# A change to a kernel

A Trainium2 kernel in Tile for eight cores. Each change is traced through the code before it is run; then its result is given, and at the end why.

## The inputs

From the reference program:

~~~python
D_MODEL = 1024
BATCH = 1
SEQ = 512
DEPTH = 1
HEAD_DIM = 64
GDN_HEADS = 6
GDN_CONV = 4
GDN_CHUNK = 64
GDN_WIDTH = GDN_HEADS * HEAD_DIM
NSA_HEADS = 6
NSA_KV_HEADS = 2
NSA_GROUP = NSA_HEADS // NSA_KV_HEADS
NSA_WIDTH = NSA_HEADS * HEAD_DIM
NSA_KV_WIDTH = NSA_KV_HEADS * HEAD_DIM
CMP_LEN = 32
CMP_STRIDE = 16
CMP_HIDDEN = 256
SEL_BLOCK = 64
SEL_TOPK = 16
WINDOW = 512
Q_BLOCK = 128
FORCED_SCORE = 1e4
POOL_WINDOWS = (2, 4, 8, 16)
POOL_GROUP_DIM = 64
POOL_WIDTH = 4 * POOL_GROUP_DIM
D_MIX = GDN_WIDTH + NSA_WIDTH + POOL_WIDTH
IN_SPLITS = (3 * GDN_WIDTH, GDN_WIDTH, GDN_HEADS, GDN_HEADS, NSA_WIDTH, 6 * NSA_KV_WIDTH, 3 * NSA_HEADS, POOL_WIDTH)
D_IN = 3 * GDN_WIDTH + GDN_WIDTH + GDN_HEADS + GDN_HEADS + NSA_WIDTH + 6 * NSA_KV_WIDTH + 3 * NSA_HEADS + POOL_WIDTH
D_FF = 4 * D_MODEL
EPS = 1e-6
kernel_name = "hymba_gdn_nsa_pool_hybrid"
~~~

The reference program's inputs, by name, type and shape, before any split over the cores:

~~~text
x: bfloat16 [1, 512, 1024]
norm_mix: bfloat16 [1, 1024]
w_in: bfloat16 [1, 1024, 2974]
conv_w: bfloat16 [1, 4, 1152]
a_log: bfloat16 [1, 6]
dt_bias: bfloat16 [1, 6]
gdn_norm: bfloat16 [1, 64]
nsa_q_norm: bfloat16 [1, 64]
nsa_k_norm: bfloat16 [1, 3, 64]
cmp_pos: bfloat16 [1, 2, 32, 64]
cmp_w1: bfloat16 [1, 2, 2048, 256]
cmp_w2: bfloat16 [1, 2, 256, 64]
pool_w: bfloat16 [1, 4, 64, 64]
pool_scale: bfloat16 [1, 256]
w_out: bfloat16 [1, 1024, 1024]
norm_ffn: bfloat16 [1, 1024]
w_ffn1: bfloat16 [1, 1024, 4096]
w_ffn2: bfloat16 [1, 4096, 1024]
~~~

## The kernel

This version passes the check below. Parts that the changes do not touch are left out, as marked.

~~~python
import numpy as np
import ml_dtypes
from concourse import mybir
import concourse.bass as bass
AX = ("core_a", "core_b", "hbm")
RG = [list(range(8))]
BF = mybir.dt.bfloat16
F16 = mybir.dt.float16
F32 = mybir.dt.float32
AF = mybir.ActivationFunctionType
OP = mybir.AluOpType
AL = mybir.AxisListType
NEG = -1.0e30
NTAB = 576 + 320 + 128 + 512 + 264 + 128
def input_shard_spec():
    return {"w_ffn1": (None, None, AX), "w_ffn2": (None, AX, None)}
def _tables():
    p = np.arange(128)
    b = ml_dtypes.bfloat16
    cb = np.zeros((128, 256), np.float32)
    cb[:, 0:128] = np.eye(128)
    cb[:, 128:256] = (p[:, None] // 64 == p[None, :] // 64)
# ... lines 23 to 63 left out
def kernel(tc, ins, outs):
    nc = tc.nc
    V, S, G, T = nc.vector, nc.scalar, nc.gpsimd, nc.tensor
# ... lines 67 to 70 left out
    sp = nc.sync
    pid = sp.partition_id()
    import contextlib
    with contextlib.ExitStack() as st:
        sb = st.enter_context(tc.sbuf_pool(name="sb", bufs=1))
# ... lines 76 to 78 left out
        def PA(shape, dt=F32, nm="a"):
            return pa.tile(shape, dt, name=nm, tag="a")
        def PB(shape, dt=F32, nm="b"):
            return pb.tile(shape, dt, name=nm, tag="b")
        def act(o, i, f, **k):
            return S.activation(out=o, in_=i, func=f, **k)
        pin = tc.keep_in_program_order
        def warm(rhs, n, K=128):
            wz = PB([128, 512], F32, "wz")
            for i in range(n):
                T.matmul(wz[0:K, 0:rhs.shape[-1]], lhsT=ident[0:K, 0:K], rhs=rhs, start=True, stop=True)
        S.preload_act_table_set("natural_log_exp_and_others")
        xin = sb.tile([128, 4, 1024], BF, name="xin", tag="TG1")
        xr = ins["x"].rearrange("o (t p) d -> p (o t) d", p=128)
        cb = sb.tile([128, 256], BF, name="cb")
        nrow = sb.tile([8, 128], BF, name="nrow")
        sp.dma_start(out=xin[:, 0, :], in_=xr[:, 0, :])
        sp.dma_start(out=cb[:], in_=cb_d[:, :])
        sp.dma_start(out=nrow[:], in_=ins["norm_mix"].rearrange("o (k p) -> (o k) p", p=128))
        for t in range(1, 4):
            sp.dma_start(out=xin[:, t, :], in_=xr[:, t, :])
        ident = cb[:, 0:128]
        bones = cb[:, 128:256]
        win = ins["w_in"]
        wt = sb.tile([128, 3, 8, 128], BF, name="wt", tag="TG7")
# ... lines 104 to 111 left out
        wv = win[0].rearrange("(k p) c -> p k c", p=128)
        sp.dma_start(out=wt[:, 0], in_=wv[:, :, bass.ds(off0, 128)])
        sp.dma_start(out=wt[:, 1, :, 0:64], in_=wv[:, :, bass.ds(l0, 64)])
        sp.dma_start(out=wt[:, 1, :, 64:128], in_=wv[:, :, bass.ds(l1, 64)])
        sp.dma_start(out=wt[:, 2], in_=wv[:, :, bass.ds(offg, 128)])
        vrow = sb.tile([64, 128], BF, name="vrow")
        V.memset(vrow[:], 0.0)
# ... lines 119 to 125 left out
        tab = sb.tile([128, NTAB], BF, name="tab")
        sp.dma_start(out=tab[:], in_=tab_d[bass.ds(pid, 1)].rearrange("o p c -> (o p) c"))
        mk = tab[:, 0:576]
        ch = tab[0:64, 576:896].bitcast(F16).rearrange("p (a b) -> p a b", b=64)
# ... lines 130 to 133 left out
        ab = sb.tile([64, 2, 6], BF, name="ab")
        sp.dma_start(out=ab[:, 0, :], in_=ins["a_log"][0:1, :].to_broadcast([64, 6]))
        sp.dma_start(out=ab[:, 1, :], in_=ins["dt_bias"][0:1, :].to_broadcast([64, 6]))
        prow = sb.tile([64, 128], BF, name="prow")
        sp.dma_start(out=prow[:].rearrange("p (a d) -> p a d", a=2),
                     in_=ins["cmp_pos"].rearrange("o k i d -> (o k i) d").unsqueeze(1).to_broadcast([64, 2, 64]))
        xo = sb.tile([64, 1024], BF, name="xo")
        sp.dma_start(out=xo[:], in_=ins["x"][0, bass.ds(pid * 64, 64), :])
        w2t = sb.tile([128, 2, 2, 64], BF, name="w2t")
        sp.dma_start(out=w2t[:].rearrange("p c k d -> p (c k) d"), in_=ins["cmp_w2"][0].rearrange("c (k p) d -> p (c k) d", p=128))
        pw = sb.tile([128, 2, 128], BF, name="pw")
        G.memset(pw[:], 0.0)
        for hf in range(2):
            sp.dma_start(out=pw[64 * hf:64 * hf + 64, :, 64 * hf:64 * hf + 64],
                         in_=ins["pool_w"][0, hf:4:2].rearrange("g c d -> c g d"))
        w1t = sb.tile([128, 2, 16, 256], BF, name="w1t", tag="TG4")
        wo = sb.tile([128, 8, 1024], BF, name="wo", tag="TG5")
        def load_w1(c):
            for j in range(2):
                pin(sp.dma_start(out=w1t[64 * j:64 * j + 64, c],
                                 in_=ins["cmp_w1"][0, c, 1024 * j:1024 * j + 1024].rearrange("(i d) h -> d i h", d=64)))
        eps = sb.tile([128, 1], F32, name="eps")
        V.memset(eps[:], 1e-6)
        def rstd_small(o, ss, n, p=128):
            t_ = wk.tile([128, 16], F32, name="rs_t")
            w_ = o.shape[-1]
            act(t_[0:p, 0:w_], ss, AF.Ln, scale=1.0 / n, bias=eps[0:p, :])
            act(o, t_[0:p, 0:w_], AF.Exp, scale=-0.5)
        def sigm(o, i, p, shape, nm, e=None):
            act(o, i, AF.Exp, scale=-1.0)
            (e or V).tensor_scalar(out=o, in0=o, scalar1=1e18, scalar2=None, op0=OP.min)
            act(o, o, AF.Ln, bias=1.0)
            act(o, o, AF.Exp, scale=-1.0)
        ss = sb.tile([128, 4], F32, name="ss")
        rs = sb.tile([128, 4], F32, name="rs")
        hT = sb.tile([128, 8, 512], BF, name="hT", tag="TG2")
        ncol = sb.tile([128, 8], F32, name="ncol")
        vcol = sb.tile([128, 64], F32, name="vcol")
        for t in range(4):
            jk = wk.tile([128, 1024], BF, name="jk")
            if t % 2 == 0:
                act(jk[:], xin[:, t, :], AF.Square, accum_out=ss[:, t:t + 1])
            else:
                V.scalar_tensor_tensor(out=jk[:], in0=xin[:, t, :], scalar=1.0, in1=xin[:, t, :],
                                       op0=OP.mult, op1=OP.mult, accum_out=ss[:, t:t + 1])
            rstd_small(rs[:, t:t + 1], ss[:, t:t + 1], 1024)
            hh = wk.tile([128, 1024], BF, name="hh")
            V.tensor_scalar(out=hh[:], in0=xin[:, t, :], scalar1=rs[:, t:t + 1], scalar2=None, op0=OP.mult)
            if t == 0:
                ps = PA([128, 8], BF, "ncps")
                T.transpose(ps[:], nrow[:], ident[0:8, 0:8])
                V.tensor_copy(out=ncol[:], in_=ps[:])
            ps = PA([128, 8, 128], BF, "hps")
            for k in range(8):
                T.transpose(ps[:, k, :], hh[:, 128 * k:128 * k + 128], ident)
            S.copy(out=hT[:, 0:4, 128 * t:128 * t + 128], in_=ps[:, 0:4, :])
            V.tensor_copy(out=hT[:, 4:8, 128 * t:128 * t + 128], in_=ps[:, 4:8, :])
        for t in range(3):
            for k in range(8):
                (G if k % 3 == 2 else V).tensor_scalar(out=wt[:, t, k, :], in0=wt[:, t, k, :], scalar1=ncol[:, k:k + 1],
                                                   scalar2=1.0, op0=OP.mult, op1=OP.mult)
        ps = PB([128, 64], BF, "vcps")
        pin(T.transpose(ps[:, 0:64], vrow[:], ident[0:64, 0:64]))
        pin(V.tensor_copy(out=vcol[:], in_=ps[:]))
        sA = sb.tile([128, 8, 2, 67], BF, name="sA", tag="TG9")
        V.memset(sA[:, 0, :, 0:3], 0.0)
        for t in range(2):
            ps = PA([128, 8, 64], F32, "ip")
            for k in range(8):
                T.matmul(ps[:], lhsT=wt[:, t, k, :], rhs=hT[:, k, :], start=(k == 0), stop=(k == 7))
            S.copy(out=sA[:, :, t, 3:67], in_=ps[:])
            V.tensor_copy(out=sA[:, 1:8, t, 0:3], in_=ps[:, 0:7, 61:64])
        dg = sb.tile([128, 36, 128], BF, name="dg", tag="TG3")
        for i in (3, 4, 5, 0, 1, 2, 6, 7, 8):
            for k in range(4):
                j = 9 * k + i
                if k == 3:
                    act(dg[:, j, :], ident, AF.Copy, scale=vcol[:, 18 + j:19 + j])
                else:
                    (G if i >= 6 or (k == 2 and i < 3) else V).tensor_scalar(out=dg[:, j, :], in0=ident, scalar1=vcol[:, 18 + j:19 + j],
                                                    scalar2=1.0, op0=OP.mult, op1=OP.mult)
        A = sb.tile([128, 8, 2, 67], BF, name="A")
        with tc.collective(replica_groups=RG, shared_outs=[A[:]], sems=1) as cc:
            inc = cc.remote_dma_broadcast_einops(A[:], sA[:], remote_sem=cc.sems[0], rearrange="R p S t f -> S p R t f")
            cc.wait_inc(cc.sems[0], inc, acquire=[A[:]])
        gt = sb.tile([1, 2], BF, name="gt")
        pin(sp.dma_start(out=gt[:, 0:1], in_=A[0:1, 0, 0, 0:1]))
        load_w1(0)
        psg = PB([128, 512], F32, "ipg")
        for k in range(8):
            T.matmul(psg[:], lhsT=wt[:, 2, k, :], rhs=hT[:, k, :], start=(k == 0), stop=(k == 7))
        sq = sb.tile([128, 512], BF, name="ksq")
        act(sq[:], psg[:], AF.Square)
        pss = PB([128, 512], F32, "kss")
        T.matmul(pss[:], lhsT=bones, rhs=sq[:], start=True, stop=True)
        kl = sb.tile([128, 512], F32, name="kl", tag="TG13")
        act(kl[:], pss[:], AF.Ln, scale=1.0 / 64, bias=eps[:])
        kr = sb.tile([128, 512], F32, name="kr", tag="TG14")
        act(kr[:], kl[:], AF.Exp, scale=pc[:, 128:129])
        sB = sb.tile([128, 512], BF, name="sB")
        V.tensor_tensor(out=sB[:], in0=psg[:], in1=kr[:], op=OP.mult)
        B8 = sb.tile([128, 8, 512], BF, name="B8")
        with tc.collective(replica_groups=RG, shared_outs=[B8[:]], sems=1) as cc:
            inc = cc.remote_dma_broadcast_einops(B8[:], sB[:], remote_sem=cc.sems[0], repeat="R p f -> S p R f")
            cc.wait_inc(cc.sems[0], inc, acquire=[B8[:]])
        pin(sp.dma_start(out=gt[:, 1:2], in_=B8[0:1, 0, 0:1]))
        load_w1(1)
        for i in range(4):
            pin(sp.dma_start(out=wo[:, 2 * i:2 * i + 2], in_=ins["w_out"][0, 256 * i:256 * i + 256].rearrange("(k p) d -> p k d", p=128)))
        f1 = sb.tile([128, 8, 512], BF, name="f1", tag="TG1")
        for i in range(2):
            pin(sp.dma_start(out=f1[:, 4 * i:4 * i + 4], in_=ins["w_ffn1"][0, 512 * i:512 * i + 512].rearrange("(k p) d -> p k d", p=128)))
        f2 = sb.tile([128, 4, 1024], BF, name="f2", tag="TG2")
        for i in range(2):
            pin(sp.dma_start(out=f2[:, 2 * i:2 * i + 2], in_=ins["w_ffn2"][0, 256 * i:256 * i + 256].rearrange("(k p) d -> p k d", p=128)))
        def tile_of(i):
            return (i, 0) if i < 8 else (0, 1)
        def bch(ap):
            return ap.unsqueeze(2).to_broadcast([64, 6, 64])
        def bcm(ap, n=6):
            return ap.unsqueeze(1).to_broadcast([64, n, 64])
        bgp = PA([64, 128], BF, "bgp")
        T.transpose(bgp[:], A[:, 7, 1, 3:67], ident)
        qkv = sb.tile([128, 9, 64], BF, name="qkv")
        def conv(lo, hi, e):
            n = hi - lo
            cp = PA([128, n, 64], F32, "cp")
            for i in range(lo, hi):
                r_, t_ = tile_of(i)
                for k in range(4):
                    T.matmul(cp[:, i - lo, :], lhsT=dg[:, 9 * k + i, :], rhs=A[:, r_, t_, k:k + 64],
                             start=(k == 0), stop=(k == 3))
            sg = sb.tile([128, n, 64], F32, name=f"sg{lo}")
            sigm(sg[:], cp[:], 128, [n, 64], "c", e)
            V.tensor_tensor(out=qkv[:, lo:hi, :], in0=cp[:], in1=sg[:], op=OP.mult)
        with tc.high_priority():
            conv(0, 6, V)
            sq6 = sb.tile([128, 6, 64], BF, name="sq6")
            V.tensor_tensor(out=sq6[:], in0=qkv[:, 0:6, :], in1=qkv[:, 0:6, :], op=OP.mult)
            sp6 = PA([128, 6, 64], F32, "sp6")
            T.matmul(sp6[:], lhsT=bones, rhs=sq6[:], start=True, stop=True)
            l6 = sb.tile([128, 6, 64], F32, name="l6", tag="l6")
            act(l6[:], sp6[:], AF.Ln, bias=eps[:])
            r6 = sb.tile([128, 6, 64], F32, name="r6", tag="r6")
            act(r6[:], l6[:], AF.Exp, scale=-0.5)
            kq0 = sb.tile([64, 3, 2, 2, 64], F16, name="kq0")
            qd0 = sb.tile([64, 3, 2, 64], F32, name="qd0")
            for hf in range(2):
                P_ = slice(64 * hf, 64 * hf + 64)
                V.tensor_tensor(out=kq0[:, :, hf, 0, :], in0=qkv[P_, 3:6, :], in1=r6[P_, 3:6, :], op=OP.mult)
        conv(6, 9, G)
        for hf in range(2):
            P_ = slice(64 * hf, 64 * hf + 64)
            G.tensor_tensor(out=kq0[:, :, hf, 1, :], in0=qkv[P_, 0:3, :], in1=r6[P_, 0:3, :], op=OP.mult)
        khT = sb.tile([128, 3, 64], BF, name="khT")
        bg = sb.tile([64, 128], F32, name="bg")
        V.tensor_copy(out=bg[:], in_=bgp[:])
        al = sb.tile([64, 6], F32, name="al")
        act(al[:], ab[:, 0, :], AF.Exp)
        t2 = sb.tile([64, 2, 6], F32, name="t2")
        V.tensor_scalar(out=t2[:, 0, :], in0=bg[:, 0:6], scalar1=-1.0, scalar2=None, op0=OP.mult)
        V.tensor_tensor(out=t2[:, 1, :], in0=bg[:, 6:12], in1=ab[:, 1, :], op=OP.add)
        t2n = sb.tile([64, 2, 6], F32, name="t2n")
        V.scalar_tensor_tensor(out=t2n[:], in0=t2[:], scalar=-1.0, in1=t2[:], op0=OP.mult, op1=OP.min)
        t2e = sb.tile([64, 2, 6], F32, name="t2e")
        act(t2e[:], t2n[:], AF.Exp)
        t2l = sb.tile([64, 2, 6], F32, name="t2l")
        act(t2l[:], t2e[:], AF.Ln, bias=1.0)
        spl = sb.tile([64, 2, 6], F32, name="spl")
        V.scalar_tensor_tensor(out=spl[:], in0=t2[:], scalar=0.0, in1=t2l[:], op0=OP.max, op1=OP.add)
        lnb = sb.tile([64, 6], F32, name="lnb")
        V.tensor_scalar(out=lnb[:], in0=spl[:, 0, :], scalar1=-1.0, scalar2=None, op0=OP.mult)
        gg = sb.tile([64, 6], F32, name="gg")
        V.scalar_tensor_tensor(out=gg[:], in0=spl[:, 1, :], scalar=-1.0, in1=al[:], op0=OP.mult, op1=OP.mult)
        tri, id32, on32 = cf[:, 0:64], cf[:, 64:128], cf[:, 128:256]
        gtri = sb.tile([64, 6, 64], F32, name="gtri", tag="TG10")
        gtrb = sb.tile([64, 6, 64], F32, name="gtrb", tag="TG11")
        lid = sb.tile([64, 6, 64], F32, name="lid", tag="TG12")
        V.tensor_tensor(out=gtri[:], in0=bcm(tri), in1=bch(gg[:]), op=OP.mult)
        G.tensor_tensor(out=lid[:], in0=bcm(id32), in1=bch(lnb[:]), op=OP.mult)
        G.tensor_tensor(out=gtrb[:], in0=gtri[:], in1=lid[:], op=OP.add)
        gcp = PA([64, 2, 6], F32, "gcp")
        T.matmul(gcp[:, 0, :], lhsT=tri, rhs=gg[:], start=True, stop=True)
        T.matmul(gcp[:, 1, :], lhsT=on32[:, 0:64], rhs=gg[:], start=True, stop=True)
        gc = sb.tile([64, 2, 6], F32, name="gc")
        V.tensor_copy(out=gc[:], in_=gcp[:])
        beg = sb.tile([64, 6], F32, name="beg")
        V.tensor_tensor(out=beg[:], in0=gc[:, 0, :], in1=lnb[:], op=OP.add)
        DT = sb.tile([64, 2, 6, 64], F32, name="DT", tag="TG8")
        for v_, src in ((0, gtri), (1, gtrb)):
            gp = PA([64, 6, 64], F32, "gp")
            T.matmul(gp[:], lhsT=on32[:, 0:64], rhs=src[:], start=True, stop=False)
            T.matmul(gp[:], lhsT=ident[0:64, 0:64], rhs=bcm(cm[:, v_, :]), start=False, stop=True)
            df = wk.tile([64, 6, 64], F32, name="df")
            V.tensor_tensor(out=df[:], in0=gp[:], in1=bch(gc[:, 0, :]), op=OP.subtract)
            act(DT[:, v_], df[:], AF.Exp)
        egp = PA([128, 6, 64], F32, "egp")
        T.matmul(egp[:], lhsT=on32, rhs=gtri[:], start=True, stop=True)
        dn = sb.tile([64, 6, 64], F32, name="dn", tag="TG13")
        V.tensor_tensor(out=dn[:], in0=bch(beg[:]), in1=egp[0:64], op=OP.subtract)
        G.tensor_tensor(out=dn[:], in0=dn[:], in1=bcm(cn), op=OP.add)
        DN = sb.tile([64, 6, 64], F32, name="DN")
        act(DN[:], dn[:], AF.Exp)
        DB = sb.tile([64, 6, 64], F32, name="DB", tag="TG14")
        G.tensor_tensor(out=DB[:], in0=DT[:, 1], in1=bcm(ch[:, 1, :]), op=OP.mult)
        egr = sb.tile([128, 6, 64], F32, name="egr")
        act(egr[0:64], egp[0:64], AF.Exp)
        gcb = sb.tile([64, 6], F32, name="gcb")
        V.tensor_tensor(out=gcb[:], in0=gc[:, 1, :], in1=gc[:, 0, :], op=OP.subtract)
        kds = sb.tile([64, 6], F32, name="kds")
        act(kds[:], gcb[:], AF.Exp)
        gl = sb.tile([64, 6], F32, name="gl")
        act(gl[:], gc[:, 1, :], AF.Exp)
        begx = sb.tile([64, 6], F32, name="begx")
        act(begx[:], beg[:], AF.Exp)
        beta = sb.tile([64, 6], F32, name="beta")
        act(beta[:], lnb[:], AF.Exp)
        id16 = ch[:, 0, :]
        V.tensor_tensor(out=khT[:], in0=qkv[:, 3:6, :], in1=r6[:, 3:6, :], op=OP.mult)
# ... lines 353 to 357 left out
        rhs = sb.tile([64, 6, 128], F16, name="rhs")
        kd = sb.tile([64, 6, 64], F16, name="kd")
        ktv = ktp[:].rearrange("p a (b d) -> p (a b) d", d=64)
        vtv = vtp[:].rearrange("p a (b d) -> p (a b) d", d=64)
        V.tensor_tensor(out=rhs[:, :, 0:64], in0=vtv, in1=bch(beta[:]), op=OP.mult)
        V.tensor_tensor(out=rhs[:, :, 64:128], in0=ktv, in1=bch(begx[:]), op=OP.mult)
        V.tensor_tensor(out=kd[:], in0=ktv, in1=bch(kds[:]), op=OP.mult)
        glI = sb.tile([64, 6, 64], F32, name="glI", tag="TG12")
# ... lines 366 to 369 left out
        for b_ in range(2):
# ... lines 371 to 376 left out
            ub = sb.tile([64, 3, 64], F16, name=f"Ub{b_}")
            V.tensor_tensor(out=ub[:], in0=kp[:], in1=DB[:, hs, :], op=OP.mult)
            lb = sb.tile([64, 3, 64], F16, name=f"Lb{b_}")
            V.tensor_tensor(out=lb[:], in0=kp[:], in1=DN[:, hs, :], op=OP.mult)
            u_ = sb.tile([64, 3, 64], F16, name=f"U{b_}")
            V.tensor_tensor(out=u_[:], in0=kp[:], in1=DT[:, 1, hs, :], op=OP.mult)
            yx = sb.tile([64, 2, 3, 64], F16, name=f"YX0{b_}")
            V.scalar_tensor_tensor(out=yx[:, 0], in0=ub[:], scalar=-1.0, in1=bcm(id16, 3), op0=OP.mult, op1=OP.add)
            V.scalar_tensor_tensor(out=yx[:, 1], in0=lb[:], scalar=-1.0, in1=bcm(id16, 3), op0=OP.mult, op1=OP.add)
            um = sb.tile([64, 2, 3, 64], F16, name=f"Um{b_}")
            for i in range(2):
                G.tensor_tensor(out=um[:, i], in0=u_[:], in1=bcm(ch[:, 2 + i, :], 3), op=OP.mult)
            U.append(u_), Uc[0].append(ub), Lc[0].append(lb), YX.append(yx), Um.append(um)
        def ev(b_, o, i):
            if b_ == 0:
                S.copy(out=o, in_=i)
            else:
                V.tensor_copy(out=o, in_=i)
        def mm3(p_, f):
            for h in range(3):
                ops = f(h)
                for i, (l, r) in enumerate(ops):
                    T.matmul(p_[:, h, :], lhsT=l, rhs=r, start=(i == 0), stop=(i == len(ops) - 1))
        def ul(lev):
            for b_ in range(2):
                uc, lc = Uc[-1][b_], Lc[-1][b_]
                p_ = PA([64, 2, 3, 64], F32, "ul")
                mm3(p_[:, 0], lambda h: [(uc[:, h, :], lc[:, h, :])])
                mm3(p_[:, 1], lambda h: [(lc[:, h, :], uc[:, h, :])])
                l2 = sb.tile([64, 3, 64], F16, name=f"l2_{lev}{b_}")
                S.copy(out=l2[:], in_=p_[:, 0])
                u2 = sb.tile([64, 3, 64], F16, name=f"u2_{lev}{b_}")
                V.tensor_copy(out=u2[:], in_=p_[:, 1])
                if b_ == 0:
                    Uc.append([u2]), Lc.append([l2])
                    Uc[-2], Uc[-1] = Uc[-1], Uc[-2]
                    Lc[-2], Lc[-1] = Lc[-1], Lc[-2]
                else:
                    Uc[-2].append(u2), Lc[-2].append(l2)
                    Uc[-2], Uc[-1] = Uc[-1], Uc[-2]
                    Lc[-2], Lc[-1] = Lc[-1], Lc[-2]
        def yxs(lev):
            for b_ in range(2):
                uc, lc, yx = Uc[lev + 1][b_], Lc[lev + 1][b_], YX[b_]
                p_ = PA([64, 2, 3, 64], F32, "yx")
                mm3(p_[:, 0], lambda h: [(lc[:, h, :], yx[:, 0, h, :]), (id16, yx[:, 0, h, :])])
                mm3(p_[:, 1], lambda h: [(uc[:, h, :], yx[:, 1, h, :]), (id16, yx[:, 1, h, :])])
                yn = sb.tile([64, 2, 3, 64], F16, name=f"YX{lev + 1}{b_}")
                ev(b_, yn[:], p_[:])
                YX[b_] = yn
        for f, lev in ((ul, 0), (ul, 1), (yxs, 0), (ul, 2), (yxs, 1), (yxs, 2)):
            f(lev)
        for lev in range(2):
            W = []
            for b_ in range(2):
                yx, um = YX[b_], Um[b_]
                p_ = PA([64, 3, 64], F32, "wp")
                mm3(p_, lambda h: [(um[:, lev, h, :], yx[:, 1, h, :])])
                w_ = sb.tile([64, 3, 64], F16, name=f"W_{lev}{b_}")
                if b_ == 0:
                    S.mul(out=w_[:], in_=p_[:], mul=-1.0)
                else:
                    V.tensor_scalar(out=w_[:], in0=p_[:], scalar1=-1.0, scalar2=None, op0=OP.mult)
                W.append(w_)
            for b_ in range(2):
                yx, w_ = YX[b_], W[b_]
                n = 2 - lev
                p_ = PA([64, n, 3, 64], F32, "yx2")
                mm3(p_[:, 0], lambda h: [(w_[:, h, :], yx[:, 0, h, :]), (id16, yx[:, 0, h, :])])
                if lev == 0:
                    mm3(p_[:, 1], lambda h: [(yx[:, 0, h, :], w_[:, h, :]), (id16, yx[:, 1, h, :])])
                yn = sb.tile([64, n, 3, 64], F16, name=f"YM{lev}{b_}")
                ev(b_, yn[:], p_[:])
                YX[b_] = yn
        u = sb.tile([64, 6, 64], BF, name="u")
        w = sb.tile([64, 6, 64], F16, name="w")
        sE = sb.tile([64, 2, 6, 64], BF, name="sE")
        for b_ in range(2):
            yx = YX[b_]
            up = PA([64, 3, 128], F32, "up")
            for j in range(3):
                T.matmul(up[:, j, :], lhsT=yx[:, 0, j, :], rhs=rhs[:, 3 * b_ + j, :], start=True, stop=True)
            hs = slice(3 * b_, 3 * b_ + 3)
            V.tensor_copy(out=w[:, hs, :], in_=up[:, :, 64:128])
            S.copy(out=u[:, hs, :], in_=up[:, :, 0:64])
        for b_ in range(2):
            hs = slice(3 * b_, 3 * b_ + 3)
            mp = PA([64, 2, 3, 64], F32, "mp")
            mm3(mp[:, 0], lambda j: [(w[:, 3 * b_ + j, :], kd[:, 3 * b_ + j, :])])
            mm3(mp[:, 1], lambda j: [(kd[:, 3 * b_ + j, :], u[:, 3 * b_ + j, :])])
            V.tensor_tensor(out=sE[:, 0, hs].bitcast(F16), in0=glI[:, hs, :], in1=mp[:, 0], op=OP.subtract)
            S.copy(out=sE[:, 1, hs], in_=mp[:, 1])
        E8 = sb.tile([64, 8, 2, 6, 64], BF, name="E8")
        with tc.collective(replica_groups=RG, shared_outs=[E8[:]], sems=1) as cc:
            inc = cc.remote_dma_broadcast_einops(E8[:], sE[:], remote_sem=cc.sems[0], repeat="R p a h f -> S p R a h f")
            cc.wait_inc(cc.sems[0], inc, acquire=[E8[:]])
        ctx.__exit__(None, None, None)
        qkT = sb.tile([64, 6, 64], F16, name="qkT")
        GT = sb.tile([64, 6, 64], F16, name="GT")
        for b_ in range(2):
            hs = slice(3 * b_, 3 * b_ + 3)
            kp = PA([64, 3, 64], F32, "kpq")
            mm3(kp, lambda j: [(kq0[:, (3 * b_ + j) // 2, (3 * b_ + j) % 2, 0, :], kq0[:, (3 * b_ + j) // 2, (3 * b_ + j) % 2, 1, :])])
            V.scalar_tensor_tensor(out=qkT[:, hs, :], in0=kp[:], scalar=0.125, in1=DT[:, 0, hs, :], op0=OP.mult, op1=OP.mult)
        for hf in range(2):
            V.scalar_tensor_tensor(out=qd0[:, :, hf, :], in0=kq0[:, :, hf, 1, :], scalar=0.125,
                                   in1=egr[0:64].rearrange("p (a b) t -> p a b t", b=2)[:, :, hf, :], op0=OP.mult, op1=OP.mult)
        gp_ = PA([64, 6, 64], F32, "gtp")
        for h in range(6):
            T.matmul(gp_[:, h, :], lhsT=w[:, h, :], rhs=qkT[:, h, :], start=True, stop=True)
        V.tensor_tensor(out=GT[:], in0=qd0[:].rearrange("p a b t -> p (a b) t"), in1=gp_[:], op=OP.subtract)
        ge = sb.tile([64, 18], F32, name="ge")
        act(ge[:], bg[:, 64:82], AF.Exp, scale=-1.0)
        gde = sb.tile([64, 18], F32, name="gde")
        V.tensor_scalar(out=gde[:], in0=ge[:], scalar1=1.0, scalar2=1e30, op0=OP.add, op1=OP.min)
        gate = sb.tile([64, 6, 3], F32, name="gate")
        V.reciprocal(out=gate[:].rearrange("p a b -> p (a b)"), in_=gde[:])
        zf = A[:, 1:4, 1, 3:67]
        zr = sb.tile([128, 3, 64], F32, name="zr")
        sigm(zr[:], zf, 128, [3, 64], "z", G)
        zs = sb.tile([128, 3, 64], BF, name="zs")
        V.scalar_tensor_tensor(out=zs[:], in0=zf, scalar=vcol[:, 54:55], in1=zr[:], op0=OP.mult, op1=OP.mult)
        ztp = PB([64, 3, 128], BF, "ztp")
        for i in range(3):
            T.transpose(ztp[:, i, :], zs[:, i, :], ident)
        zt = sb.tile([64, 384], F32, name="zt")
        S.copy(out=zt[:], in_=ztp[:].rearrange("p a b -> p (a b)"))
        y = sb.tile([64, 768], BF, name="y")
        pv = V.partition_id()
        with tc.high_priority():
            S8 = sb.tile([64, 8, 6, 64], BF, name="S8", tag="TG7")
            V.memset(S8[:, 0], 0.0)
            for j in range(7):
                for b_ in range(2):
                    sp2 = PA([64, 3, 64], F32, "sp2")
                    hs = slice(3 * b_, 3 * b_ + 3)
                    T.matmul(sp2[:], lhsT=ident[0:64, 0:64], rhs=E8[:, j, 1, hs, :], start=True, stop=(j == 0))
                    if j > 0:
                        for i in range(3):
                            h = 3 * b_ + i
                            T.matmul(sp2[:, i, :], lhsT=E8[:, j, 0, h, :].bitcast(F16), rhs=S8[:, j, h, :],
                                     start=False, stop=(i == 2))
                    (V.tensor_copy if b_ else S.copy)(out=S8[:, j + 1, hs, :], in_=sp2[:])
            Sc = sb.tile([64, 6, 64], BF, name="Sc")
            S8f = S8[:].rearrange("p r h f -> p (r h f)")
            V.tensor_copy(out=Sc[:].rearrange("p h f -> p (h f)"), in_=S8f[:, bass.ds(pv * 384, 384)])
            op_ = PA([64, 6, 64], F32, "op")
            for h in range(6):
                T.matmul(op_[:, h, :], lhsT=qkT[:, h, :], rhs=u[:, h, :], start=True, stop=False)
                T.matmul(op_[:, h, :], lhsT=GT[:, h, :], rhs=Sc[:, h, :], start=False, stop=True)
            osq = sb.tile([64, 6, 64], F32, name="osq", tag="TG10")
            act(osq[:], op_[:], AF.Square)
            on = sb.tile([64, 6, 64], F32, name="on", tag="TG11")
            V.tensor_tensor(out=on[:].rearrange("p h f -> p (h f)"), in0=op_[:].rearrange("p h f -> p (h f)"), in1=zt[:], op=OP.mult)
            oss = sb.tile([64, 6], F32, name="oss")
            V.tensor_reduce(out=oss[:], in_=osq[:], axis=AL.X, op=OP.add)
            ors = sb.tile([64, 6], F32, name="ors")
            rstd_small(ors[:], oss[:], 64, p=64)
            V.tensor_tensor(out=y[:, 0:384].rearrange("p (h f) -> p h f", f=64), in0=on[:], in1=bch(ors[:]), op=OP.mult)
        yT = sb.tile([128, 8, 64], BF, name="yT")
        nqf = A[:, 4:7, 1, 3:67]
        nsq = sb.tile([128, 3, 64], BF, name="nsq")
        G.tensor_tensor(out=nsq[:], in0=nqf, in1=nqf, op=OP.mult)
        nsp = PB([128, 3, 64], F32, "nsp")
        T.matmul(nsp[:], lhsT=bones, rhs=nsq[:], start=True, stop=True)
        nl = sb.tile([128, 3, 64], F32, name="nl")
        act(nl[:], nsp[:], AF.Ln, scale=1.0 / 64, bias=eps[:])
        nr = sb.tile([128, 3, 64], F32, name="nr")
        act(nr[:], nl[:], AF.Exp, scale=-0.5)
        gqk = sb.tile([128, 3], F32, name="gqk")
        V.tensor_scalar(out=gqk[:], in0=vcol[:, 56:59], scalar1=vcol[:, 55:56], scalar2=0.125, op0=OP.mult, op1=OP.mult)
        qn = sb.tile([128, 3, 4, 64], BF, name="qn")
# ... lines 549 to 551 left out
        VA = sb.tile([128, 2, 4, 2, 65], BF, name="VA")
        G.memset(VA[:, :, :, :, 64:65], 1.0)
        for br in range(2):
            vp = PB([128, 4, 128], BF, "vp")
            for kt in range(4):
                T.transpose(vp[:, kt, :], B8[:, 3 + 2 * br, 128 * kt:128 * kt + 128], ident)
            (V.tensor_copy if br else S.copy)(out=VA[:, br, :, :, 0:64], in_=vp[:].rearrange("p k (g d) -> p k g d", d=64))
        pp = PB([128, 64], BF, "pp")
        T.transpose(pp[:], prow[:], ident[0:64, 0:64])
        kc2 = sb.tile([128, 2, 2, 512], BF, name="kc2", tag="TG6")
        for g in range(2):
            for j in range(2):
                n_ = 512 - 16 * j
                G.tensor_copy(out=kc2[64 * j:64 * j + 64, :, g, 0:496], in_=B8[64 * g:64 * g + 64, 0:2, 16 * j:16 * j + 496])
        for j in range(2):
            V.tensor_copy(out=kc2[64 * j:64 * j + 64, :, 0, 496:512],
# ... lines 568 to 577 left out
        hb = sb.tile([128, 4], F32, name="hb")
        hpv = hp[:].rearrange("p a b c -> p (a b) c")
        V.tensor_copy(out=hb[:], in_=hpv[:, :, 63])
        hx = sb.tile([128, 4, 62], F32, name="hx")
        V.tensor_tensor(out=hx[:].rearrange("p c (g b) -> p c g b", g=2), in0=hp[:].rearrange("p a b (g t) -> p (a b) g t", g=2)[:, :, :, 0:31],
                        in1=hb[:].unsqueeze(2).unsqueeze(3).to_broadcast([128, 4, 2, 31]), op=OP.add)
        hr = sb.tile([128, 4, 62], F32, name="hr")
        sigm(hr[:], hx[:], 128, [4, 62], "h", G)
        hid = sb.tile([128, 2, 2, 62], BF, name="hid")
        V.tensor_tensor(out=hid[:].rearrange("p a b c -> p (a b) c"), in0=hx[:], in1=hr[:], op=OP.mult)
# ... lines 588 to 592 left out
        ksq2 = sb.tile([128, 31], BF, name="ksq2")
# ... lines 594 to 596 left out
        kcl = sb.tile([128, 31], F32, name="kcl")
        act(kcl[:], kssp[:], AF.Ln, scale=1.0 / 64, bias=eps[:])
        kcr = sb.tile([128, 31], F32, name="kcr")
        act(kcr[:], kcl[:], AF.Exp, scale=-0.5)
        kcn = sb.tile([128, 32], BF, name="kcn")
        V.memset(kcn[:], 0.0)
        V.tensor_tensor(out=kcn[:, 0:31], in0=kcp[:], in1=kcr[:], op=OP.mult)
        Vm = sb.tile([128, 4, 65], BF, name="Vm")
# ... lines 605 to 614 left out
        pcs = sb.tile([128, 2, 2, 32], F32, name="pcs")
        for g in range(2):
# ... lines 617 to 621 left out
            mx = wk.tile([128, 2], F32, name="mx")
            V.tensor_reduce(out=mx[:], in_=scp[:], axis=AL.X, op=OP.max)
            V.tensor_tensor(out=pcs[:, g], in0=scp[:], in1=mx[:].unsqueeze(2).to_broadcast([128, 2, 32]), op=OP.subtract)
        pce = sb.tile([128, 4, 32], BF, name="pce")
        act(pce[:], pcs[:].rearrange("p a b c -> p (a b) c"), AF.Exp)
        pcm = sb.tile([128, 4, 32], BF, name="pcm")
        V.tensor_tensor(out=pcm[:], in0=pce[:], in1=mk[:, 544:576].unsqueeze(1).to_broadcast([128, 4, 32]), op=OP.mult)
        pctp = PB([128, 128], BF, "pctp")
        T.transpose(pctp[:], pcm[:].rearrange("p a b -> p (a b)"), ident)
        pcT = sb.tile([128, 128], BF, name="pcT")
        S.copy(out=pcT[:], in_=pctp[:])
        avc = sb.tile([64, 2, 3, 65], F32, name="avc")
        for hf in range(2):
# ... lines 635 to 641 left out
        avs = sb.tile([64, 2, 6, 65], F32, name="avs")
        PTs = {}
        def score(g, ti):
# ... lines 645 to 653 left out
            nm = wk.tile([128, 1], F32, name="nm")
            V.tensor_reduce(out=nm[:], in_=sp_[:], axis=AL.X, op=OP.max, negate=True)
            pe = wk.tile([128, 512], BF, name="pe")
            act(pe[:], sp_[:], AF.Exp, bias=nm[:])
            return pe
        def ptrans(g, ti, pe):
            ptp = PB([128, 4, 128], BF, "ptp")
            for kt in range(4):
                T.transpose(ptp[:, kt, :], pe[:, 128 * kt:128 * kt + 128], ident)
            PT = sb.tile([128, 4, 128], BF, name=f"PT{g}{ti}")
            V.tensor_copy(out=PT[:], in_=ptp[:])
            PTs[g, ti] = PT
# ... lines 666 to 673 left out
        for br in range(2):
            av = PB([64, 6, 65], F32, "av")
            for g in range(2):
                for t in range(3):
                    PT, c0 = (PTs[g, br], 64 * t) if t < 2 else (PTs[g, 2], 64 * br)
                    for kt in range(4):
                        T.matmul(av[:, 3 * g + t, :], lhsT=PT[:, kt, c0:c0 + 64], rhs=VA[:, br, kt, g, :],
                                 start=(kt == 0), stop=(kt == 3))
            S.copy(out=avs[:, br], in_=av[:])
        avcv = avc[:].rearrange("p g t d -> p (g t) d")
        wgt = sb.tile([64, 3, 6], F32, name="wgt")
        sums = sb.tile([64, 3, 6], F32, name="sums")
        V.tensor_scalar(out=sums[:, 0, :], in0=avcv[:, :, 64], scalar1=1e-30, scalar2=None, op0=OP.max)
        V.tensor_copy(out=sums[:, 1:3, :], in_=avs[:, :, :, 64])
        V.reciprocal(out=sums[:], in_=sums[:])
        V.tensor_tensor(out=wgt[:], in0=sums[:], in1=gate[:].rearrange("p h b -> p b h"), op=OP.mult)
        os_ = []
        for br in range(3):
            o_ = sb.tile([64, 6, 64], F32, name=f"ob{br}", tag=("l6", "r6", "obz")[br])
            src = avcv if br == 0 else avs[:, br - 1]
            (G if br == 1 else V).tensor_tensor(out=o_[:], in0=src[:, :, 0:64], in1=bch(wgt[:, br, :]), op=OP.mult)
            os_.append(o_)
        V.tensor_tensor(out=os_[0][:], in0=os_[0][:], in1=os_[2][:], op=OP.add)
        V.tensor_tensor(out=y[:, 384:768].rearrange("p (h d) -> p h d", d=64), in0=os_[0][:], in1=os_[1][:], op=OP.add)
        uw = sb.tile([128, 2, 80], F32, name="uw", tag="TG14")
        B8f = B8[:].rearrange("p r f -> p (r f)")
        for t in range(2):
            V.tensor_copy(out=uw[:, t, :], in_=B8f[:, bass.ds(pv * 64 + (6 + t) * 512 - 16, 80)])
        V.tensor_scalar(out=uw[:, :, 0:16], in0=uw[:, :, 0:16], scalar1=pc[:, 129:130], scalar2=None, op0=OP.mult)
        sw = []
        prev, wd = uw, 80
        for i, sh in enumerate((1, 2, 4, 8)):
            n_ = sb.tile([128, 2, 80], F32, name=f"sw{i}")
            lo = 2 * sh - 1
            G.tensor_tensor(out=n_[:, :, lo:80], in0=prev[:, :, lo:80], in1=prev[:, :, lo - sh:80 - sh], op=OP.add)
            sw.append(n_)
            prev = n_
        mn = sb.tile([128, 2, 64], F32, name="mn")
        for gi in range(4):
            P_ = slice(64 * (gi % 2), 64 * (gi % 2) + 64)
            G.tensor_tensor(out=mn[P_, gi // 2, :], in0=sw[gi][P_, gi // 2, 16:80],
                            in1=pc[P_, 64 * (gi // 2):64 * (gi // 2) + 64], op=OP.mult)
        mu = sb.tile([128, 2, 64], BF, name="mu")
        G.tensor_tensor(out=mu[:], in0=mn[:], in1=uw[:, :, 16:80], op=OP.subtract)
        pop = PB([128, 2, 64], F32, "pop")
        for t in range(2):
            T.matmul(pop[:, t, :], lhsT=pw[:, t, :], rhs=mu[:, t, :], start=True, stop=True)
        for t in range(2):
            V.tensor_scalar(out=yT[:, 6 + t, :], in0=pop[:, t, :], scalar1=vcol[:, 16 + t:17 + t], scalar2=None, op0=OP.mult)
        for half in (1, 0):
            yp_ = PB([128, 3, 64], BF, "ytp")
            for i in range(3):
                c0 = 384 * half + 128 * i
                T.transpose(yp_[:, i, :], y[:, c0:c0 + 128], ident[0:64, 0:64])
            S.copy(out=yT[:, 3 * half:3 * half + 3, :], in_=yp_[:])
        x2 = sb.tile([64, 1024], F32, name="x2")
        xb = sb.tile([64, 1024], BF, name="xb", tag="TG8")
        sH = sb.tile([128, 8, 64], BF, name="sH")
        wps = [PA([64, 512], F32, "wop") for n in range(2)]
        for ks in ((6, 7), (3, 4, 5), (0, 1, 2)):
            for n in range(2):
                for k in ks:
                    T.matmul(wps[n][:], lhsT=yT[:, k, :], rhs=wo[:, k, 512 * n:512 * n + 512], start=(k == 6), stop=(k == 2))
        for n in range(2):
            ns = slice(512 * n, 512 * n + 512)
            V.tensor_tensor(out=xb[:, ns], in0=wps[n][:], in1=xo[:, ns], op=OP.add)
            hp2 = PB([128, 4, 64], BF, "hp2")
            for k in range(4):
                T.transpose(hp2[:, k, :], xb[:, 512 * n + 128 * k:512 * n + 128 * k + 128], ident[0:64, 0:64])
            V.tensor_tensor(out=sH[:, 4 * n:4 * n + 4, :], in0=hp2[:],
                            in1=vcol[:, 8 + 4 * n:12 + 4 * n].unsqueeze(2).to_broadcast([128, 4, 64]), op=OP.mult)
        warm(sH[:].rearrange("p k f -> p (k f)"), 9)
        H8 = sb.tile([128, 8, 8, 64], BF, name="H8", tag="TG3")
        with tc.collective(replica_groups=RG, shared_outs=[H8[:]], sems=1) as cc:
            inc = cc.remote_dma_broadcast_einops(H8[:], sH[:], remote_sem=cc.sems[0], repeat="R p k f -> S p R k f")
            cc.wait_inc(cc.sems[0], inc, acquire=[H8[:]])
        s2 = sb.tile([64, 2], F32, name="s2")
        for n in range(2):
            ns = slice(512 * n, 512 * n + 512)
            V.tensor_tensor(out=x2[:, ns], in0=wps[n][:], in1=xo[:, ns], op=OP.add)
            jk2 = wk.tile([64, 512], F32, name="jk2", tag="jk")
            act(jk2[:], x2[:, ns], AF.Square, accum_out=s2[:, n:n + 1])
        s2t = sb.tile([64, 1], F32, name="s2t")
        V.tensor_tensor(out=s2t[:], in0=s2[:, 0:1], in1=s2[:, 1:2], op=OP.add)
        r2l = sb.tile([64, 1], F32, name="r2l")
        act(r2l[:], s2t[:], AF.Ln, scale=1.0 / 1024, bias=eps[0:64, :])
        r2 = sb.tile([64, 1], F32, name="r2")
        act(r2[:], r2l[:], AF.Exp, scale=-1.0)
        aT = sb.tile([128, 4, 512], BF, name="aT", tag="TG6")
        for m in range(4):
            fp = PA([128, 512], F32, "fp")
            for k in range(8):
                T.matmul(fp[:], lhsT=f1[:, k, 128 * m:128 * m + 128], rhs=H8[:, :, k, :], start=(k == 0), stop=(k == 7))
            rl = wk.tile([128, 512], BF, name="rl")
            act(rl[:], fp[:], AF.Relu)
            V.tensor_tensor(out=aT[:, m, :], in0=rl[:], in1=fp[:], op=OP.mult)
        ov = out.rearrange("o (r p) d -> p (o r) d", p=64)
        for n, (c0, cw) in enumerate(((0, 512), (512, 256), (768, 256))):
            ns = slice(c0, c0 + cw)
            part = sb.tile([64, 8, cw], BF, name=f"part{n}", tag=("TG4", "TG3", "TG7")[n])
            for t in range(4):
                fp = PB([128, cw], F32, "fp2")
                for m in range(4):
                    T.matmul(fp[:], lhsT=aT[:, m, 128 * t:128 * t + 128], rhs=f2[:, m, ns], start=(m == 0), stop=(m == 3))
                V.tensor_copy(out=part[:, 2 * t, :], in_=fp[0:64, :])
                S.copy(out=part[:, 2 * t + 1, :], in_=fp[64:128, :])
            red = sb.tile([64, cw], BF, name=f"red{n}", tag=("TG13", "TG14", "TG9")[n])
            with tc.collective(replica_groups=RG, shared_outs=[red[:]], shared_ins=[part[:]], sems=1) as cc:
                inc = cc.remote_dma_broadcast_einops(red[:], part[:], remote_sem=cc.sems[0], reduce="R p S d -> S p d", op=OP.add)
                cc.wait_inc(cc.sems[0], inc, acquire=[red[:]], acquire_for_writing=[part[:]])
            fin = sb.tile([64, cw], BF, name=f"fin{n}")
            V.scalar_tensor_tensor(out=fin[:], in0=red[:], scalar=r2[:, 0:1], in1=x2[:, ns], op0=OP.mult, op1=OP.add)
            O8 = sb.tile([64, 8, cw], BF, name=f"O8{n}", tag=("TG5", "TG1", "TG6")[n])
            with tc.collective(replica_groups=RG, shared_outs=[O8[:]], sems=1) as cc:
                inc = cc.remote_dma_broadcast_einops(O8[:], fin[:], remote_sem=cc.sems[0], repeat="R p d -> S p R d")
                cc.wait_inc(cc.sems[0], inc, acquire=[O8[:]])
            sp.dma_start(out=ov[:, :, ns], in_=O8[:])
~~~

## The check

Each version is built for the chip and then run in the instruction-level simulator with its race detector on. The run must end, and the outputs must be finite and agree with the reference within bounds. A version can fail by a data race, a semaphore race, a deadlock, NaN or inf, wrong values, a read of memory that it has not written, or a refusal by the build. The simulator fills memory that was never written with NaN and refuses most reads of bytes that still belong to an earlier tile. Tile gives a tile its slot at its first write; tiles of one tag take their slots in the order in which the code first writes them, while other ready work may be reordered; a deadlock over slots is found when the kernel is built.

## Change 1, to the kernel above

~~~diff
--- before.py
+++ after.py
@@ -171,7 +171,7 @@
         vcol = sb.tile([128, 64], F32, name="vcol")
         for t in range(4):
             jk = wk.tile([128, 1024], BF, name="jk")
-            if t % 2 == 0:
+            if t != 1:
                 act(jk[:], xin[:, t, :], AF.Square, accum_out=ss[:, t:t + 1])
             else:
                 V.scalar_tensor_tensor(out=jk[:], in0=xin[:, t, :], scalar=1.0, in1=xin[:, t, :],
@@ -186,8 +186,11 @@
             ps = PA([128, 8, 128], BF, "hps")
             for k in range(8):
                 T.transpose(ps[:, k, :], hh[:, 128 * k:128 * k + 128], ident)
-            S.copy(out=hT[:, 0:4, 128 * t:128 * t + 128], in_=ps[:, 0:4, :])
-            V.tensor_copy(out=hT[:, 4:8, 128 * t:128 * t + 128], in_=ps[:, 4:8, :])
+            if t == 3:
+                S.copy(out=hT[:, 0:4, 128 * t:128 * t + 128], in_=ps[:, 0:4, :])
+                V.tensor_copy(out=hT[:, 4:8, 128 * t:128 * t + 128], in_=ps[:, 4:8, :])
+            else:
+                V.tensor_copy(out=hT[:, :, 128 * t:128 * t + 128], in_=ps[:])
         for t in range(3):
             for k in range(8):
                 (G if k % 3 == 2 else V).tensor_scalar(out=wt[:, t, k, :], in0=wt[:, t, k, :], scalar1=ncol[:, k:k + 1],
@@ -197,10 +200,14 @@
         pin(V.tensor_copy(out=vcol[:], in_=ps[:]))
         sA = sb.tile([128, 8, 2, 67], BF, name="sA", tag="TG9")
         V.memset(sA[:, 0, :, 0:3], 0.0)
+        ips = [PA([128, 8, 64], F32, "ip") for t in range(2)]
+        for hf in range(2):
+            for t in range(2):
+                for k in range(8):
+                    T.matmul(ips[t][:, 4 * hf:4 * hf + 4], lhsT=wt[:, t, k, :], rhs=hT[:, k, 256 * hf:256 * hf + 256],
+                             start=(k == 0), stop=(k == 7))
         for t in range(2):
-            ps = PA([128, 8, 64], F32, "ip")
-            for k in range(8):
-                T.matmul(ps[:], lhsT=wt[:, t, k, :], rhs=hT[:, k, :], start=(k == 0), stop=(k == 7))
+            ps = ips[t]
             S.copy(out=sA[:, :, t, 3:67], in_=ps[:])
             V.tensor_copy(out=sA[:, 1:8, t, 0:3], in_=ps[:, 0:7, 61:64])
         dg = sb.tile([128, 36, 128], BF, name="dg", tag="TG3")
@@ -217,8 +224,6 @@
             inc = cc.remote_dma_broadcast_einops(A[:], sA[:], remote_sem=cc.sems[0], rearrange="R p S t f -> S p R t f")
             cc.wait_inc(cc.sems[0], inc, acquire=[A[:]])
         gt = sb.tile([1, 2], BF, name="gt")
-        pin(sp.dma_start(out=gt[:, 0:1], in_=A[0:1, 0, 0, 0:1]))
-        load_w1(0)
         psg = PB([128, 512], F32, "ipg")
         for k in range(8):
             T.matmul(psg[:], lhsT=wt[:, 2, k, :], rhs=hT[:, k, :], start=(k == 0), stop=(k == 7))
@@ -237,6 +242,7 @@
             inc = cc.remote_dma_broadcast_einops(B8[:], sB[:], remote_sem=cc.sems[0], repeat="R p f -> S p R f")
             cc.wait_inc(cc.sems[0], inc, acquire=[B8[:]])
         pin(sp.dma_start(out=gt[:, 1:2], in_=B8[0:1, 0, 0:1]))
+        load_w1(0)
         load_w1(1)
         for i in range(4):
             pin(sp.dma_start(out=wo[:, 2 * i:2 * i + 2], in_=ins["w_out"][0, 256 * i:256 * i + 256].rearrange("(k p) d -> p k d", p=128)))
@@ -466,7 +472,7 @@
             mm3(mp[:, 1], lambda j: [(kd[:, 3 * b_ + j, :], u[:, 3 * b_ + j, :])])
             V.tensor_tensor(out=sE[:, 0, hs].bitcast(F16), in0=glI[:, hs, :], in1=mp[:, 0], op=OP.subtract)
             S.copy(out=sE[:, 1, hs], in_=mp[:, 1])
-        E8 = sb.tile([64, 8, 2, 6, 64], BF, name="E8")
+        E8 = sb.tile([64, 8, 2, 6, 64], BF, name="E8", tag="TG16")
         with tc.collective(replica_groups=RG, shared_outs=[E8[:]], sems=1) as cc:
             inc = cc.remote_dma_broadcast_einops(E8[:], sE[:], remote_sem=cc.sems[0], repeat="R p a h f -> S p R a h f")
             cc.wait_inc(cc.sems[0], inc, acquire=[E8[:]])
@@ -767,24 +773,28 @@
             rl = wk.tile([128, 512], BF, name="rl")
             act(rl[:], fp[:], AF.Relu)
             V.tensor_tensor(out=aT[:, m, :], in0=rl[:], in1=fp[:], op=OP.mult)
+        pieces = ((0, 512), (512, 256), (768, 256))
+        parts = [sb.tile([64, 8, cw], BF, name=f"part{n}", tag=("TG4", "TG3", "TG7")[n]) for n, (c0, cw) in enumerate(pieces)]
+        reds = [sb.tile([64, cw], BF, name=f"red{n}", tag=("TG13", "TG14", "TG9")[n]) for n, (c0, cw) in enumerate(pieces)]
+        O8s = [sb.tile([64, 8, cw], BF, name=f"O8{n}", tag=("TG5", "TG1", "TG16")[n]) for n, (c0, cw) in enumerate(pieces)]
+        with tc.collective(replica_groups=RG, shared_outs=[r[:] for r in reds + O8s], shared_ins=[p[:] for p in parts], sems=6) as cc:
+            incs = []
+            for n, (c0, cw) in enumerate(pieces):
+                part = parts[n]
+                for t in range(4):
+                    fp = PB([128, cw], F32, "fp2")
+                    for m in range(4):
+                        T.matmul(fp[:], lhsT=aT[:, m, 128 * t:128 * t + 128], rhs=f2[:, m, c0:c0 + cw], start=(m == 0), stop=(m == 3))
+                    V.tensor_copy(out=part[:, 2 * t, :], in_=fp[0:64, :])
+                    S.copy(out=part[:, 2 * t + 1, :], in_=fp[64:128, :])
+                incs.append(cc.remote_dma_broadcast_einops(reds[n][:], part[:], remote_sem=cc.sems[n], reduce="R p S d -> S p d", op=OP.add))
+            for n, (c0, cw) in enumerate(pieces):
+                cc.wait_inc(cc.sems[n], incs[n], acquire=[reds[n][:]], acquire_for_writing=[parts[n][:]])
+                fin = sb.tile([64, cw], BF, name=f"fin{n}")
+                V.scalar_tensor_tensor(out=fin[:], in0=reds[n][:], scalar=r2[:, 0:1], in1=x2[:, c0:c0 + cw], op0=OP.mult, op1=OP.add)
+                incs.append(cc.remote_dma_broadcast_einops(O8s[n][:], fin[:], remote_sem=cc.sems[3 + n], repeat="R p d -> S p R d"))
+            for n, (c0, cw) in enumerate(pieces):
+                cc.wait_inc(cc.sems[3 + n], incs[3 + n], acquire=[O8s[n][:]])
         ov = out.rearrange("o (r p) d -> p (o r) d", p=64)
-        for n, (c0, cw) in enumerate(((0, 512), (512, 256), (768, 256))):
-            ns = slice(c0, c0 + cw)
-            part = sb.tile([64, 8, cw], BF, name=f"part{n}", tag=("TG4", "TG3", "TG7")[n])
-            for t in range(4):
-                fp = PB([128, cw], F32, "fp2")
-                for m in range(4):
-                    T.matmul(fp[:], lhsT=aT[:, m, 128 * t:128 * t + 128], rhs=f2[:, m, ns], start=(m == 0), stop=(m == 3))
-                V.tensor_copy(out=part[:, 2 * t, :], in_=fp[0:64, :])
-                S.copy(out=part[:, 2 * t + 1, :], in_=fp[64:128, :])
-            red = sb.tile([64, cw], BF, name=f"red{n}", tag=("TG13", "TG14", "TG9")[n])
-            with tc.collective(replica_groups=RG, shared_outs=[red[:]], shared_ins=[part[:]], sems=1) as cc:
-                inc = cc.remote_dma_broadcast_einops(red[:], part[:], remote_sem=cc.sems[0], reduce="R p S d -> S p d", op=OP.add)
-                cc.wait_inc(cc.sems[0], inc, acquire=[red[:]], acquire_for_writing=[part[:]])
-            fin = sb.tile([64, cw], BF, name=f"fin{n}")
-            V.scalar_tensor_tensor(out=fin[:], in0=red[:], scalar=r2[:, 0:1], in1=x2[:, ns], op0=OP.mult, op1=OP.add)
-            O8 = sb.tile([64, 8, cw], BF, name=f"O8{n}", tag=("TG5", "TG1", "TG6")[n])
-            with tc.collective(replica_groups=RG, shared_outs=[O8[:]], sems=1) as cc:
-                inc = cc.remote_dma_broadcast_einops(O8[:], fin[:], remote_sem=cc.sems[0], repeat="R p d -> S p R d")
-                cc.wait_inc(cc.sems[0], inc, acquire=[O8[:]])
-            sp.dma_start(out=ov[:, :, ns], in_=O8[:])
+        for n, (c0, cw) in enumerate(pieces):
+            sp.dma_start(out=ov[:, :, c0:c0 + cw], in_=O8s[n][:])
~~~

### Trace

1. Hunks in order.
 - Square for `t` 2 and 3: `t == 2` joins `t == 0` on ScalarE and only `t == 1` stays on VectorE with `if t != 1`, so t=3 also moves; touches `jk`, `ss`.
 - `hT` evacuation: one VectorE copy for t=0,1,2, the split pair for t=3; one PSUM tile "hps".
 - In-projection: two PA tiles `ips`, four matmul groups over token halves; `sA` reads unchanged.
 - Removed: the DMA into `gt[:, 0:1]` from `A`; `load_w1(0)` moves behind the B8 gate.
 - `E8` gets tag TG16.
 - Tail: three reduce collectives and three broadcast collectives become one collective with six semaphores; `parts`, `reds`, `O8s` are all listed at its opening; O8 piece 2 moves from TG6 to TG16.

2. Square. Is the activation legal and complete? t=0,2,3 write `ss[:, t:t+1]` by `accum_out`, t=1 by VectorE's accumulator. All four columns are written before `rstd_small` reads each. `jk` rotates in its own tag as before. Closed.

3. `hT` copy. `ps` is [128, 8, 128] bf16, 2048 bytes, one bank. A VectorE read of bf16 in PSUM at element alignment is legal, and the output [128, 8, 128] into `hT[:, :, 128t:128t+128]` has the same shape. For t=0 it fills columns 0-127, for t=2 256-383, and t=3 fills 384-511 by the pair. Every one of the eight k rows is covered.

4. In-projection. `ips[t]` is 8*64*4 = 2048 bytes, one bank each. Does a second `start=True` in the same bank destroy a sum? Order: hf=0,t=0 writes columns 0-255 for k=0..7 and stops; hf=0,t=1 does so in the other tile's bank; hf=1,t=0 starts on columns 256-511. By the Trainium skill's PSUM page, `first_mm` clears the bits over the whole bank, not the data, and the first group is finished by then, so nothing later adds into it. Its later k matmuls touch only columns 256-511, whose bits are set by its own k=0. The rhs `hT[:, k, 256:512]` has 256 columns and the output 4*64 = 256. Closed.

5. Slots of PA. Two "a" tiles are live together. `wps` is also a list of two PA tiles, held while matmuls interleave between them, so two slots likely exist. First writes come in list order: `ips[0]`, then `ips[1]`; no third PA tile is needed before either is read. No slot cycle.

6. `gt` and `load_w1`. Column 0 of `gt` is no longer written; no printed line reads `gt`. The removed DMA waited for A, and served only to hold back the w1 loads on the queue. `load_w1(0)` still writes `w1t[:, 0]` ahead of its readers, which are in left-out lines; Tile derives the wait from the tile. No needed wait was removed.

7. TG16. `E8` takes 8*2*6*64*2 = 12288 bytes, as under its own name; `O8s[2]` takes 8*256*2 = 4096 bytes and fits. TG6 still holds `kc2` and `aT`. Would `O8s[2]` in TG6 have blocked? Yes, since `aT` is read inside the new block; with TG16 the earlier holder is `E8`, last read in the `S8` loop. Space is neutral.

8. Other tags at the opening. TG5 held `wo`, last read by `wps`; TG1 held `f1` and TG3 `H8`, last read by the "fp" matmuls before the block; TG4 `w1t`, TG7 `S8`, TG13 `dn`, TG14 `uw`, TG9 `sA` are all finished earlier. None of them is read inside the block, and `f2` (TG2) is not reused. No cycle over slots.

9. Semaphores. `cc.sems[0..2]` serve the reductions, `cc.sems[3..5]` the broadcasts, each with one sending call and one wait on its own `incs[n]` or `incs[3 + n]`. After the first loop `incs` has 3 entries; the second appends indexes 3, 4, 5. No semaphore counts two streams. Closed.

10. Landing space. `reds` and `O8s` are shared outputs from the opening, so a peer's write into them is covered there as for `A` and `B8`. `fin` is written locally and then sent, as with `sH`; the sender's own dependency covers it.

11. `parts` is different. Question: who orders a peer's read of `part` after its writer? The before version writes all of `part[:, 2 * t, :]` and `part[:, 2 * t + 1, :]` first, and only then opens `tc.collective(... shared_ins=[part[:]] ...)`. The arguments point to peers reading it: the reduce `"R p S d -> S p d"` folds eight cores' parts into one destination, and only this form names a shared input, and only it releases the source by `acquire_for_writing=[part[:]]` after the remote count. Sources merely sent, `sA`, `sB`, `sE`, `sH`, `fin`, are named in neither place.

12. Under that reading, take core 0 and core 5, n=0. Both open the block with `parts[0]` unwritten. Whatever tells core 0 that core 5's shared input is usable is tied to the opening; for it to cover the data, core 5's copies have to come before it. Now the copies for t=0 (rows 0 and 1), t=1, t=2 and t=3 (rows 6 and 7) come after. Core 0's reduction waits on core 0's own copies into its `parts[0]`, and then reads core 5's `parts[0][:, 0]`. The semaphore `sems[0]` counts the end of reductions, so it cannot order the start. n=1 and n=2 have the same shape: between a piece's copies and its reduce call no printed line crosses cores.

13. Could the reduce call itself carry a handshake after local writes? Nothing printed shows a second one, and the Trainium skill does not say. If it does, the block is sound. If not, core 5's VectorE and ScalarE writes of `part` and core 0's read are unordered. The eight cores run the same code, so the bytes are likely written in time and the values right; what remains is the missing order, which a race detector reports.

14. Weighing. Steps 2 to 10 close on printed lines. The one open access is the remote read of `parts`, written after the collective that publishes them has opened. The likeliest failure is a data race on a `part` buffer in the tail; a read of unwritten bytes, or a refusal of an unwritten shared input, are alternatives. A pass would depend on the reduce call synchronising the source by itself.

Verdict before the run: it fails with a data race (chance of passing: 35 in 100).

### Result

The version failed with a data race.

~~~text
concourse.bass_interp.WorkerRaceCondition: Worker process crashed during simulation: 1 (exit code 1), 2 (exit code 1), 3 (exit code 1), 4 (exit code 1), 5 (exit code 1), 6 (exit code 1), 7 (exit code 1), 8 (exit code 1)
Worker 1 raised bass_rust.RaceCondition: Multi-core race on part0_1456: prior op issued by core 0, current op issued by core 6 (detected on core 0)
READ(part0_1456) without proper synchronization with prior op WRITE(part0_1456) which is core 0 DVE instruction #184, but this READ is only synchronized with core 0 DVE instructions through #175.
Prior Instruction I-1493 : DVE TensorCopy wait:S[PE_88]>=654 out=[dt.bfloat16@part0_1456_set+3072:[[4096, 64], [1, 512]]] in=[dt.float32@fp2_1488_set:[[512, 64], [1, 512]]]  update:S[DVE_88]++1 layer=timed_kernel
Current Instruction I-1495 :  PL RemoteDMABroadcastHostgenTriggerAnt wait:S[monotonic_255]>=R[Pool_monotonic_255_cnt] out=[dt.bfloat16@red0_1459_set:[[512, 64], [1, 512]]] in=[dt.bfloat16@part0_1456_set:[[4096, 64], [1, 4096]]] contiguous_bytes=1024 remote_sem=105 remote_sem_name=collective_4_88 local_sem_update=SyncUpdate(sync_type='semaphore', id=130, ant_name='DMAHOSTGEN1_88', update_mode='sem-add-imm', update_value=16, update_reg=None) src_stride_d=1024 src_stride_i=262144 src_stride_j=0 dst_stride_s=0 dst_stride_i=262144 dst_stride_j=0 dim_i=64 dim_j=1 dst_shared=False cce=1 cce_dtype=6 r [cut]
Prior Instruction Traceback:
File "kernel.py", line 788, in kernel
V.tensor_copy(out=part[:, 2 * t, :], in_=fp[0:64, :])
Current Instruction Traceback:
File "kernel.py", line 790, in kernel
incs.append(cc.remote_dma_broadcast_einops(reds[n][:], part[:], remote_sem=cc.sems[n], reduce="R p S d -> S p d", op=OP.add))
~~~

## Trying a fix

Steps 11 and 12 found it: core 6's reduce (I-1495) reads core 0's part0 with core 0's DVE ordered only through #175, while the TensorCopy I-1493 is #184, inside the block. The opening must follow every copy into `parts`; pieces 1 and 2 share the slip.

~~~diff
--- before.py
+++ after.py
@@ -778,15 +778,16 @@
         reds = [sb.tile([64, cw], BF, name=f"red{n}", tag=("TG13", "TG14", "TG9")[n]) for n, (c0, cw) in enumerate(pieces)]
         O8s = [sb.tile([64, 8, cw], BF, name=f"O8{n}", tag=("TG5", "TG1", "TG16")[n]) for n, (c0, cw) in enumerate(pieces)]
+        for n, (c0, cw) in enumerate(pieces):
+            part = parts[n]
+            for t in range(4):
+                fp = PB([128, cw], F32, "fp2")
+                for m in range(4):
+                    T.matmul(fp[:], lhsT=aT[:, m, 128 * t:128 * t + 128], rhs=f2[:, m, c0:c0 + cw], start=(m == 0), stop=(m == 3))
+                V.tensor_copy(out=part[:, 2 * t, :], in_=fp[0:64, :])
+                S.copy(out=part[:, 2 * t + 1, :], in_=fp[64:128, :])
         with tc.collective(replica_groups=RG, shared_outs=[r[:] for r in reds + O8s], shared_ins=[p[:] for p in parts], sems=6) as cc:
             incs = []
             for n, (c0, cw) in enumerate(pieces):
-                part = parts[n]
-                for t in range(4):
-                    fp = PB([128, cw], F32, "fp2")
-                    for m in range(4):
-                        T.matmul(fp[:], lhsT=aT[:, m, 128 * t:128 * t + 128], rhs=f2[:, m, c0:c0 + cw], start=(m == 0), stop=(m == 3))
-                    V.tensor_copy(out=part[:, 2 * t, :], in_=fp[0:64, :])
-                    S.copy(out=part[:, 2 * t + 1, :], in_=fp[64:128, :])
-                incs.append(cc.remote_dma_broadcast_einops(reds[n][:], part[:], remote_sem=cc.sems[n], reduce="R p S d -> S p d", op=OP.add))
+                incs.append(cc.remote_dma_broadcast_einops(reds[n][:], parts[n][:], remote_sem=cc.sems[n], reduce="R p S d -> S p d", op=OP.add))
             for n, (c0, cw) in enumerate(pieces):
                 cc.wait_inc(cc.sems[n], incs[n], acquire=[reds[n][:]], acquire_for_writing=[parts[n][:]])
~~~

All 24 copies into `parts` now precede the opening that publishes them, so each peer's read is ordered after them. The single collective, its six semaphores and its tags stay; no buffer is added, and the slots of TG4, TG3 and TG7 are free after earlier readers. The new risk is a second fault behind this one, in the broadcasts of `fin` inside the same block or in the local reads of `reds`. Their counts are separate, so it weighs little. Chance of passing: 86 in 100.

The patched version passed the check.

The pass confirms that an opening placed after the copies closes the race; it was not run on a chip. The patch cures the fault, but piece 0's reduction can no longer start before the copies of pieces 1 and 2. "The opening must follow every copy into `parts`" holds for one shared opening only, with no handshake after the local writes: a reduce collective per piece, opened after that piece's eight copies, would also serve and keep that overlap.

## Why change 1 failed

A broadcast with `reduce=` is a pull: each receiver reads its slice of `part` from all eight cores, as the message shows for core 6 reading core 0's `part0`. The opening that lists a source in `shared_ins` is what tells peers that it is ready. Before the change each `part` was fully written before its own collective opened, and that protected these lines.

On a chip, not run, the message shows no wait between write and remote read, so a core running ahead could sum stale bytes; the overview page of the Trainium skill calls unsynchronised concurrent access a real hazard.

The trace in hindsight. Steps 11 and 12 decided it, and step 12's row arithmetic holds.

Step 1 is false in "`t == 2` joins `t == 0` on ScalarE": 2 % 2 = 0, so t=2 was there already and t=3 alone moves. Step 10 is false for `reds` in "a peer's write into them": each core pulls, so its own DMA writes its `red`.

Step 13's doubt is settled: the reduce call carries no handshake after the local writes, and the patched version passes with the same call once the opening follows them. Step 14 is false in "Steps 2 to 10 close on printed lines": step 6 rests on readers of `w1t` in left-out lines, and step 10 is false for `reds`. Step 7's reason against TG6 applied to the failing version; in the patched version the reads of `aT` come before the opening.

To carry over. For any collective, merged or not, with no handshake after the local writes, check that every buffer a peer reads by `reduce=` is fully written before the collective that lists it in `shared_ins` opens; a push needs only the sender's own writes done and the destination released.
